# A change to a kernel

A Trainium2 kernel in raw Bass. Each change is traced through the code before it is run; then its result is given, and at the end why.

## The inputs

From the reference program:

~~~python
D_MODEL = 1024
BATCH = 1
SEQ = 1024
DEPTH = 1
CHUNK = 64
HEAD_DIM = 64
RWKV_HEADS = 8
D_RWKV = RWKV_HEADS * HEAD_DIM
SB_HEADS = 8
D_SB = SB_HEADS * HEAD_DIM
DECAY_LORA = 64
AAA_LORA = 64
GATE_LORA = 128
D_FF = 4 * D_MODEL
Q_BLOCK = 128
DEEPNORM_ALPHA = (2.0 * DEPTH) ** 0.25
DEEPNORM_BETA = (8.0 * DEPTH) ** -0.25
LN_EPS = 1e-5
ADALN_EPS = 1e-6
GN_EPS = 64e-5
RW_SIZES = (D_RWKV, D_RWKV, D_RWKV, DECAY_LORA, AAA_LORA, GATE_LORA)
REST_SIZES = (D_SB, D_SB, D_SB, D_MODEL, D_MODEL)
D_SHIFT = sum(RW_SIZES)
D_IN = D_SHIFT + sum(REST_SIZES)
kernel_name = 'rwkv7_stickbreaking_hybrid_deepnorm_adaln'
_drawn_inputs = setup_inputs
def setup_inputs(seed: int = 0) -> dict:
    key = jax.random.key(seed)
    ks = jax.random.split(key, 28)
    nrm = lambda i, shape, s: jax.random.normal(ks[i], shape, jnp.float32) * s
    L = DEPTH
    beta = DEEPNORM_BETA
    col_scale = jnp.concatenate([
        jnp.ones((2 * D_RWKV,), jnp.float32), jnp.full((D_RWKV,), beta, jnp.float32),
        jnp.ones((DECAY_LORA + AAA_LORA + GATE_LORA + 2 * D_SB,), jnp.float32),
        jnp.full((D_SB,), beta, jnp.float32), jnp.ones((2 * D_MODEL,), jnp.float32)])
    return {
        'x': nrm(0, (BATCH, SEQ, D_MODEL), 1.0),
        'c': nrm(1, (BATCH, D_MODEL), 1.0),
        'w_ada': nrm(2, (L, D_MODEL, 6 * D_MODEL), D_MODEL ** -0.5),
        'b_ada': nrm(3, (L, 6 * D_MODEL), 0.02),
        'w_in': nrm(4, (L, D_MODEL, D_IN), D_MODEL ** -0.5) * col_scale,
        'mu_shift': jax.random.uniform(ks[5], (L, D_SHIFT), jnp.float32),
        'rw_w0': jax.random.uniform(ks[6], (L, D_RWKV), jnp.float32, -6.0, 1.0),
        'rw_w2': nrm(7, (L, DECAY_LORA, D_RWKV), 0.1 * DECAY_LORA ** -0.5),
        'rw_a0': nrm(8, (L, D_RWKV), 0.5),
        'rw_a2': nrm(9, (L, AAA_LORA, D_RWKV), 0.5 * AAA_LORA ** -0.5),
        'rw_g2': nrm(10, (L, GATE_LORA, D_RWKV), GATE_LORA ** -0.5),
        'rw_kk': 0.85 + nrm(11, (L, D_RWKV), 0.05),
        'rw_ka': 1.0 + nrm(12, (L, D_RWKV), 0.05),
        'rw_rk': nrm(13, (L, RWKV_HEADS, HEAD_DIM), 0.1),
        'rw_gn_g': 1.0 + nrm(14, (L, D_RWKV), 0.05),
        'rw_gn_b': nrm(15, (L, D_RWKV), 0.02),
        'w_branch_a': nrm(16, (L, D_RWKV, D_MODEL), beta * D_RWKV ** -0.5),
        'w_branch_b': nrm(17, (L, D_SB, D_MODEL), beta * D_SB ** -0.5),
        'w_out': nrm(18, (L, D_MODEL, D_MODEL), beta * D_MODEL ** -0.5),
        'ln1_g': 1.0 + nrm(19, (L, D_MODEL), 0.05),
        'ln1_b': nrm(20, (L, D_MODEL), 0.02),
        'w_ff1': nrm(21, (L, D_MODEL, D_FF), beta * D_MODEL ** -0.5),
        'b_ff1': nrm(22, (L, D_FF), 0.02),
        'w_ff2': nrm(23, (L, D_FF, D_MODEL), beta * D_FF ** -0.5),
        'b_ff2': nrm(24, (L, D_MODEL), 0.02),
        'ln2_g': 1.0 + nrm(25, (L, D_MODEL), 0.05),
        'ln2_b': nrm(26, (L, D_MODEL), 0.02),
    }
def setup_inputs(seed=0):
    import zlib
    import numpy as np
    out = dict(_drawn_inputs(seed))
    spreads = {}
    factors = {'b_ada': 5.811,
     'rw_w2': 8.0,
     'rw_a0': 5.136,
     'rw_a2': 4.366,
     'rw_kk': 5.751,
     'rw_ka': 5.86,
     'rw_rk': 2.719,
     'rw_gn_g': 22.148,
     'rw_gn_b': 61.392,
     'ln1_b': 2.959,
     'b_ff1': 8.0,
     'b_ff2': 5.849,
     'ln2_b': 2.806}
    for name, (base, spread) in spreads.items():
        noise = np.random.default_rng([zlib.crc32(name.encode()), seed]).standard_normal(out[name].shape)
        drawn = base * np.exp(spread * noise) if base else spread * noise
        out[name] = __import__('jax').numpy.asarray(drawn.astype(out[name].dtype))
    for name, factor in factors.items():
        out[name] = (out[name] * factor).astype(out[name].dtype)
    return out
~~~

## The kernel

This version passes the check below. Parts that the changes do not touch are left out, as marked.

~~~python
from contextlib import ExitStack
import numpy as np
import concourse.bass as bass
from concourse import mybir
F32 = mybir.dt.float32
BF16 = mybir.dt.bfloat16
ALU = mybir.AluOpType
ACT = mybir.ActivationFunctionType
ds = bass.ds
P = 128
SEQ = 1024
D = 1024
KT = D // P
TT = SEQ // P
HALF = 512
DR = 512
PAIRS = DR // P
HD = 64
DFF = 4 * D
LORA_W, LORA_A, LORA_G = 64, 64, 128
D_SHIFT = 3 * DR + LORA_W + LORA_A + LORA_G
NSH = D_SHIFT // P
COL_Q, COL_K, COL_V = D_SHIFT, D_SHIFT + DR, D_SHIFT + 2 * DR
COL_GA, COL_GB = D_SHIFT + 3 * DR, D_SHIFT + 3 * DR + D
CH = 64
ALPHA = 2.0 ** 0.25
LN_EPS, ADALN_EPS, GN_EPS = 1e-5, 1e-6, 64e-5
DECAY = float(np.exp(-0.5))
EARLY_OUT = 4
ROWS = {}
_at = 0
for _name, _n in (("mu", NSH), ("w0", 8 * PAIRS), ("bff1", DFF // P), ("bada", 6 * KT)):
    ROWS[_name] = (_at, _n)
# ... lines 34 to 50 stand in the diff
    t[:, CT["misc"], 0] = i[:, 0] < HD
    t[:, CT["misc"], 1] = i[:, 0] >= HD
    t[:, CT["misc"], 2] = ADALN_EPS
# ... lines 54 to 59 stand in the diff
def credit(eng, sems):
    for s in sems:
        eng.sem_inc(s, 1)
class Turn:
    def __init__(self, p, dp, f, n):
# ... lines 65 to 87 left out
def weight_buffers(es, nc, tag, units):
    return [[es.enter_context(nc.sbuf_tensor(f"{tag}_{n}{u}", [P, KT, P], d)) for u in range(units)]
            for n, d in (("stage", F32), ("whi", BF16), ("wlo", BF16))]
def first_weights(nc, tag, buffers, source):
# ... lines 92 to 97 left out
    def split_hi(act, u):
        act.wait_ge(s_in[u], 16 * len(source(u, 0)))
        act.activation(hi[u][:], stage[u][:], ACT.Copy).then_inc(s_hi[u], 1)
# ... lines 101 to 106 left out
def split_stream(es, nc, tag, count, units, source, w_used, buffers=None):
# ... lines 108 to 112 left out
    def load_step(sp, i):
        col = i * P if isinstance(i, int) else sp.snap(i * P)
# ... lines 115 to 151 left out
ADA = {n: i * KT for i, n in enumerate(("sh1", "sc1", "g1", "sh2", "sc2", "g2"))}
ADA_PARTS = 6 * D // HALF
CPH = HALF // P
def phase_start(nc, g, a):
    with ExitStack() as es:
        sb = lambda n, s, d=F32: es.enter_context(nc.sbuf_tensor(n, s, d))
        psum = lambda n, w=HALF: es.enter_context(nc.psum_tensor(n, [P, w], F32))
        sem = lambda n: nc.alloc_semaphore(n)
        rows, crows = sb("rows", [P, P]), sb("crows", [KT, P])
# ... lines 161 to 181 left out
        NB = 4
# ... lines 183 to 232 left out
            pe.transpose(ps[0][:, 0:P], rows[:], g.tile("ident"))
# ... lines 234 to 244 left out
                    last = pe.transpose(h_ps[n % NB][:, j * P:(j + 1) * P], x[4 * h + j][:, kt * P:(kt + 1) * P], g.tile("ident"))
# ... lines 246 to 281 left out
        def _(act):
# ... lines 283 to 296 left out
            for n in range(NH):
# ... lines 298 to 303 left out
                act.activation(hf[n % NB][:], h_ps[n % NB], ACT.Identity, bias=g.ada[:, ADA["sh1"] + kt:ADA["sh1"] + kt + 1],
                               scale=g.ada[:, ADA["sc1"] + kt:ADA["sc1"] + kt + 1]).then_inc(s_hf, 1)
# ... lines 306 to 433 left out
def merge_source(a):
    w, wa, wb = (t[0].rearrange("(k p) n -> p k n", p=P) for t in (a["w_in"], a["w_branch_a"], a["w_branch_b"]))
# ... lines 436 to 443 left out
def phase_stick(nc, g, a):
    with ExitStack() as es:
        sem = lambda n: nc.alloc_semaphore(n)
        flat = lambda t: t.rearrange("p a n -> p (a n)")
# ... lines 448 to 451 left out
        o32, ahead = (es.enter_context(nc.sbuf_tensor(f"sb_{n}", [P, SEQ], F32)) for n in ("o32", "ahead"))
# ... lines 453 to 506 left out
            dve.tensor_copy(ahead[:, SEQ - P:SEQ], g.tile("ahead")).then_inc(s_zero, 1)
# ... lines 508 to 524 left out
        def _(pe):
# ... lines 526 to 542 left out
            def scores(n):
# ... lines 544 to 552 left out
                for b in range(0, nk, HALF):
                    b1 = min(nk, b + HALF)
                    for e in range(2):
                        rows = slice(HD * e, HD * e + HD)
# ... lines 557 to 568 left out
                                            g.tile("ident"))
# ... lines 570 to 606 left out
        def _(act):
# ... lines 608 to 634 left out
            def output(n):
# ... lines 636 to 639 left out
                act.activation(o32[:, i * P:(i + 1) * P], ops[:, n % 4 * P:(n % 4 + 1) * P], ACT.Copy).then_inc(s_o, 1)
                if i == LAST:
                    act.wait_ge(s_o, n + 1)
                    act.activation(g.c_hi[:, p + PAIRS, :], o32[:], ACT.Copy).then_inc(s_ohi, 1)
# ... lines 644 to 663 left out
def phase_recurrence(nc, g, a):
    with ExitStack() as es:
        sb = lambda n, s=(P, HALF): es.enter_context(nc.sbuf_tensor(f"rec_{n}", list(s), F32))
        bank = lambda n: es.enter_context(nc.psum_tensor(f"rw_{n}", [P, HALF], F32))
        NB, NT, NC, B = 8, 4, 8, 32
        TURNS = 2 * PAIRS
        wa_s, g_s = sb("wa_s"), sb("g_s")
        th, zgs = g.z[:, NSH - 2, :], g.z[:, NSH - 1, :]
        sg, av, cum, eN, kkr, tmp, k2 = (sb(n) for n in "sg av cum eN kkr tmp k2".split())
        eE, eI, w1, aN = sg, cum, sg, sb("aN")
        ar = [sb(f"ar{f}", (P, 2, HALF)) for f in range(2)]
        rk = [sb(f"rk{f}") for f in range(4)]
        wc = [sb(f"wc{f}", (P, NC)) for f in range(2)]
        bt, kt_, bh, kh = (sb(n) for n in "bt kt bh kh".split())
        kn, vn = (sb(n, (P, NT, P)) for n in "kn vn".split())
# ... lines 679 to 694 stand in the diff
        v_stage, v_hi, v_lo = value_weights(g)
        v = values(g)
        load_next, split_next, cut_next, _ = first_weights(nc, "sb", qk_buffers(g), qk_source(a))
        block = es.enter_context(nc.Block())
        c8 = lambda t: t[:].rearrange("p (c n) -> p c n", n=CH)
        q4 = lambda ps: ps[:].rearrange("p (j n) -> p j n", n=P)
        half4 = lambda ps, h: ps[:, h * 2 * P:(h + 1) * 2 * P].rearrange("p (j n) -> p j n", n=CH)
        flat = lambda t: t.rearrange("p b n -> p (b n)")
        at8 = ROWS["w0"][0]
        W0, A0, KK, KA, RK, GG, GB, OMKA = range(8)
        col = lambda t, n: g.cols[:, at8 + 8 * (t // 2) + n:at8 + 8 * (t // 2) + n + 1]
        tok = lambda t: slice(t % 2 * HALF, (t % 2 + 1) * HALF)
        zs = lambda off, t: g.z[:, off + t // 2, tok(t)]
        out_of = lambda c, t: c[:, t // 2, tok(t)]
        inside = lambda t: 0 <= t < TURNS
        def wait(eng, t, name, j=None):
            k = per_turn.get(name, 1)
            if t >= 0:
                eng.wait_ge(s[name], t * k + (k if j is None else j))
        @block.sync
        def _(sp):
            sp.dma_start(wa_s[0:LORA_W, :], a["rw_w2"][0]).then_inc(s["wa"], 16)
            sp.dma_start(wa_s[LORA_W:P, :], a["rw_a2"][0]).then_inc(s["wa"], 16)
            sp.dma_start(g_s[:], a["rw_g2"][0]).then_inc(s["gs"], 16)
            wait(sp, TURNS - 1, "rk")
            wait(sp, TURNS - 1, "RT")
# ... lines 721 to 724 left out
        def _(pool):
            def front(n):
                wait(pool, n, "cum")
                pool.tensor_tensor(sg[:], cum[:], sg[:], ALU.subtract).then_inc(s["cumE"], 1)
                wait(pool, n, "eN")
                wait(pool, n, "a")
                wait(pool, n - 1, "BT")
                pool.tensor_tensor(aN[:], av[:], eN[:], ALU.mult).then_inc(s["aN"], 1)
                wait(pool, n, "eE")
                wait(pool, n, "kkr")
                pool.tensor_tensor(w1[:], kkr[:], eE[:], ALU.mult).then_inc(s["w1"], 1)
                wait(pool, n, "eI")
                pool.tensor_tensor(ar[n % 2][:, 1, :], zs(0, n), eI[:], ALU.mult).then_inc(s["RT"], 1)
                wait(pool, n, "k2")
                wait(pool, n - 1, "M2")
                wait(pool, n - 1, "KhT")
                pool.tensor_tensor(kt_[:], k2[:], eN[:], ALU.mult).then_inc(s["KT"], 1)
# ... lines 742 to 758 left out
        def _(act):
            act.activation(th[0:LORA_W, :], th[0:LORA_W, :], ACT.Tanh).then_inc(s["th"], 1)
            act.activation(zgs, zgs, ACT.Sigmoid).then_inc(s["th"], 1)
            def keys(n):
                if not inside(n):
                    return
                wait(act, n - 1, "BT")
                wait(act, n - 1, "w1")
                act.activation(kkr[:], zs(4, n), ACT.Copy, scale=col(n, KK)).then_inc(s["kkr"], 1)
                wait(act, n - 1, "ss")
                act.activation(tmp[:], zs(4, n), ACT.Square, scale=col(n, KK)).then_inc(s["sq"], 1)
            def decay_rate(n):
                if not inside(n):
                    return
                wait(act, n - 1, "AT")
                wait(act, n, "lw")
                act.activation(sg[:], F[:], ACT.Sigmoid, bias=col(n, W0)).then_inc(s["sg"], 1)
            def learning_rate(n):
                if not inside(n):
                    return
# ... lines 779 to 785 stand in the diff
                wait(act, n - 1, "KT")
                wait(act, n, "cum")
                act.activation(eN[:], cum[:], ACT.Exp, scale=DECAY).then_inc(s["eN"], 1)
                wait(act, n, "cumE")
# ... lines 790 to 798 stand in the diff
            def state_maps(l):
# ... lines 800 to 807 stand in the diff
                if not inside(l):
                    return
                wait(act, l, "out")
                wait(act, l - 2, "var")
                for c2 in range(2):
                    act.activation(c8(ysb[l % 2])[:, c2::2, :], half4(HY[c2], 1), ACT.Copy).then_inc(s["ysb"], 1)
            def centred(l):
# ... lines 815 to 818 left out
                act.activation(yc[l % 2][:], TL[:], ACT.Copy).then_inc(s["yc"], 1)
            def squared(l):
# ... lines 821 to 823 left out
                act.activation(ysb[l % 2][:], TL[:], ACT.Square).then_inc(s["sqy"], 1)
            def deviation(l):
# ... lines 826 to 828 left out
                act.activation(ri[:], TL[:, 0:NB], ACT.Sqrt, bias=g.misc(4), scale=1.0 / HD).then_inc(s["sd"], 1)
            def high(ll):
                if not inside(ll):
                    return
                wait(act, ll, "y4")
                act.activation(out_of(g.c_hi, ll), yc[ll % 2][:], ACT.Copy).then_inc(s["yhi"], 1)
            def value_weight(kt):
                if kt == 0:
                    act.wait_ge(s["vw"], 16)
                act.activation(v_hi[:, kt, :], v_stage[:, kt, :], ACT.Copy).then_inc(s["vhi"], 1)
            def turn(t):
                f, n, l, ll, lll = t % 2, t + 1, t - 1, t - 2, t - 3
                wait(act, t, "M0")
# ... lines 842 to 872 stand in the diff
                if t == TURNS - 1:
                    for kt in range(KT):
                        value_weight(kt)
            act.wait_ge(s["th"], 2)
            decay_rate(0)
            keys(0)
            learning_rate(0)
# ... lines 880 to 883 left out
            def value(tt):
                act.wait_ge(s["vmm"], tt + 1)
                act.activation(v[tt // 4][:, :, tt % 4 * P:tt % 4 * P + P], (BAB + BCD)[tt % 4][:].rearrange("p (a n) -> p a n", n=P),
                               ACT.Copy).then_inc(s["vout"], 1)
# ... lines 888 to 904 left out
            high(end)
            split_next(act, 0)
            value(6)
            split_next(act, 1)
            value(7)
        @block.vector
# ... lines 911 to 919 stand in the diff
                if not inside(n):
                    return
                wait(dve, n, "sg")
                wait(dve, n - 1, "RT")
                dve.tensor_tensor_scan(cum[:], g.reset[:], sg[:], 0.0, ALU.mult, ALU.add).then_inc(s["cum"], 1)
            def keys(n):
                if not inside(n):
                    return
                wait(dve, n, "a")
                wait(dve, n - 1, "KT")
                dve.tensor_scalar(k2[:], av[:], col(n, KA), col(n, OMKA), ALU.mult, ALU.add).then_inc(s["t"], 1)
                wait(dve, n, "t")
                dve.tensor_tensor(k2[:], k2[:], zs(4, n), ALU.mult).then_inc(s["k2"], 1)
            def norms(n):
                if not inside(n):
                    return
                wait(dve, n, "ss")
                wait(dve, n - 1, "bc")
                dve.tensor_scalar(rn[:], F[:, 0:NB], 1e-24, None, ALU.max).then_inc(s["ssm"], 1)
                wait(dve, n, "ssm")
                dve.reciprocal(rn[:], rn[:]).then_inc(s["rn"], 1)
            def writes(n):
                if not inside(n):
                    return
                wait(dve, n, "aN")
                wait(dve, n - 1, "M0")
                wait(dve, n - 1, "BhT")
                dve.tensor_tensor(bt[:], kkr[:], aN[:], ALU.mult).then_inc(s["BT"], 1)
            def ends(n):
                if not inside(n):
                    return
                wait(dve, n, "eI")
                wait(dve, n - 2, "S")
                dve.tensor_copy(wc[n % 2][:], eI[:, CH - 1::CH]).then_inc(s["wc"], 1)
                wait(dve, n, "k2")
                dve.scalar_tensor_tensor(rk[n % 4][:], zs(0, n), col(n, RK), k2[:], ALU.mult, ALU.mult).then_inc(s["rk"], 1)
            def reads(n):
                if not inside(n):
                    return
                wait(dve, n, "bc")
                wait(dve, n, "w1")
                dve.scalar_tensor_tensor(ar[n % 2][:, 0, :], w1[:], -1.0, F[:], ALU.mult, ALU.mult).then_inc(s["AT"], 1)
            over_chunks = lambda t: wc[t % 2][:].unsqueeze(2).to_broadcast([P, NC, CH])
            def write_hats(t):
                wait(dve, t, "wc")
                wait(dve, t, "BT")
                wait(dve, t - 1, "bnT")
                dve.tensor_tensor(c8(bh), c8(bt), over_chunks(t), ALU.mult).then_inc(s["BhT"], 1)
            def key_hats(t):
                wait(dve, t, "KT")
                wait(dve, t - 1, "knT")
                dve.tensor_tensor(c8(kh), c8(kt_), over_chunks(t), ALU.mult).then_inc(s["KhT"], 1)
# ... lines 972 to 980 left out
            def state(l, c):
                if not inside(l):
                    return
                wait(dve, l, "ch", c + 1)
                if c == 0:
# ... lines 986 to 1000 stand in the diff
                wait(dve, l, "bo")
                dve.tensor_tensor(rk[l % 4][:], TL[:], zs(8, l), ALU.mult).then_inc(s["bv"], 1)
            def inverse_deviation(l):
                if not inside(l):
# ... lines 1005 to 1007 left out
            def normalised(ll):
                if not inside(ll):
                    return
                wait(dve, ll, "rb")
                wait(dve, ll, "yc")
                dve.tensor_tensor(yc[ll % 2][:], yc[ll % 2][:], TL[:], ALU.mult).then_inc(s["y1"], 1)
            def gained(ll):
                if not inside(ll):
                    return
                wait(dve, ll, "y1")
                dve.tensor_scalar(yc[ll % 2][:], yc[ll % 2][:], col(ll, GG), col(ll, GB), ALU.mult, ALU.add).then_inc(s["y2"], 1)
            def added(ll):
                if not inside(ll):
                    return
                wait(dve, ll, "y2")
                wait(dve, ll, "bv")
                dve.tensor_tensor(yc[ll % 2][:], yc[ll % 2][:], rk[ll % 4][:], ALU.add).then_inc(s["y3"], 1)
            def gated(ll):
                if not inside(ll):
                    return
                wait(dve, ll, "y3")
# ... lines 1029 to 1044 stand in the diff
                                  ALU.mult).then_inc(s["M2e"], 1)
# ... lines 1046 to 1088 stand in the diff
                wait(dve, t, "X21")
# ... lines 1090 to 1095 stand in the diff
                dve.tensor_copy(flat(PQ[:, 0:4, :]), BA[:]).then_inc(s["PQd"], 1)
            cumulate(0)
            keys(0)
            norms(0)
            writes(0)
            ends(0)
            reads(0)
# ... lines 1103 to 1109 stand in the diff
            state(end, 0)
            gained(end - 2)
            added(end - 2)
            gated(end - 2)
            for c in range(1, 3):
                state(end, c)
            bonus(end - 1)
            for c in range(3, 7):
                state(end, c)
# ... lines 1119 to 1123 left out
            gated(end - 1)
            bonus(end)
            inverse_deviation(end)
            normalised(end)
            gained(end)
            added(end)
            gated(end)
# ... lines 1131 to 1157 stand in the diff
            def spread(dst, small, done):
                for j in range(NT):
                    for e in range(2):
                        last = pe.matmul(dst[heads[e], j * P:(j + 1) * P], small[:, 2 * j + e:2 * j + e + 1].to_broadcast([P, HD]), ident,
                                         start=True, stop=True)
                last.then_inc(s[done], 1)
            def norms(n):
                if not inside(n):
                    return
                wait(pe, n, "rn")
                spread(F, rn, "bc")
            def chain(l, c):
                if not inside(l):
                    return
                if c == 0:
                    wait(pe, l, "S0")
                    wait(pe, l, "ge")
                    wait(pe, l, "HY")
                else:
                    wait(pe, l, "S", c)
                for e in range(2):
                    last = pe.matmul(HY[c % 2][heads[e], c // 2 * HD:(c // 2 + 1) * HD], gt[heads[e], c, :], st[heads[e], c, :], start=False, stop=True,
                                     skip_group_check=True)
                last.then_inc(s["ch"], 1)
            def outputs(l):
# ... lines 1183 to 1185 left out
                wait(pe, l, "ze")
                for c in range(NC):
                    at = (4 + c // 2) * CH
                    for e in range(2):
                        last = pe.matmul(HY[c % 2][heads[e], at:at + CH], st[heads[e], c, :], zt[heads[e], c * CH:(c + 1) * CH], start=False, stop=True,
                                         skip_group_check=True)
                last.then_inc(s["out"], 1)
            def centre(l):
                if not inside(l):
                    return
                wait(pe, l, "ysb")
                wait(pe, l, "bv")
                pe.matmul(TL[:], g.tile("cent"), ysb[l % 2][:], start=True, stop=True).then_inc(s["cen"], 1)
# ... lines 1199 to 1211 left out
            def gate(ll):
                if not inside(ll):
                    return
                pe.wait_ge(s["gs"], 16)
                wait(pe, ll, "y1")
                pe.matmul(TL[:], g_s[:, ll // 2 * P:(ll // 2 + 1) * P], zgs[:, tok(ll)], start=True, stop=True).then_inc(s["gm"], 1)
            def bonus(l):
                if not inside(l):
                    return
                wait(pe, l, "rk")
                wait(pe, l - 1, "y4")
                pe.matmul(TL[:], bones, rk[l % 4][:], start=True, stop=True).then_inc(s["bo"], 1)
# ... lines 1224 to 1234 left out
            def state_terms(l):
                if not inside(l):
                    return
                wait(pe, l - 1, "ysb")
# ... lines 1239 to 1248 left out
            def answer_terms(l):
# ... lines 1250 to 1257 left out
                for j in range(NT):
                    at = (4 + j) * CH
                    for e in range(2):
                        for c2 in range(2):
                            last = pe.matmul(HY[c2][heads[e], at:at + CH], PQ[rows2[c2], 4 * e + j, HD:P], W[l % 2][rows2[c2], 4 * e + j, 0, :],
                                             start=False, stop=False, skip_group_check=True)
                last.then_inc(s["HY"], 1)
            def natural(t, name, src, ps):
                for j in range(NT):
                    last = pe.transpose(ps[:, j * P:(j + 1) * P], src[:, j * P:(j + 1) * P], ident)
                last.then_inc(s[name + "T"], 1)
# ... lines 1269 to 1288 stand in the diff
                for name in ("BT", "AT", "RT"):
                    wait(pe, t, name)
                wait(pe, l, "PQa")
                wait(pe, l, "PQd")
                for j in range(NT):
                    for c2 in range(2):
                        at = (2 * j + c2) * CH
                        for e in range(2):
                            pe.matmul(BAB[e][rows2[c2], (4 + j) * CH:(5 + j) * CH], bt[heads[e], at:at + CH], ar[f][heads[e], 1, at:at + CH],
                                      start=True, stop=True)
                for j in range(NT):
                    for q in range(4):
                        at, h = (2 * j + q // 2) * CH, q % 2
                        for e in range(2):
                            reads = ar[f][heads[e], 0, at:at + CH].rearrange("p (x n) -> p x n", x=2)
                            if h:
                                reads = ar[f][heads[e], 0, at + B:at + CH].unsqueeze(1).to_broadcast([HD, 2, B])
                            last = pe.matmul(BAB[e][quads[q], j * CH:(j + 1) * CH].rearrange("p (x n) -> p x n", x=2),
                                             bt[heads[e], at + h * B:at + h * B + B], reads, start=True, stop=True)
# ... lines 1308 to 1329 stand in the diff
                        for e in range(2):
# ... lines 1331 to 1373 stand in the diff
                last.then_inc(s["T12"], 1)
                wait(pe, t, "bne")
                for e, j, b in blocks:
                    for c2 in range(2):
                        last = pe.matmul(BA[rows2[c2], b * HD:(b + 1) * HD], mk[f][rows2[c2], b, 0, :], vn[rows2[c2], j, heads[e]], start=True, stop=True)
# ... lines 1379 to 1381 left out
                for name in ("TTm", "T12e", "ane", "mve"):
                    wait(pe, t, name)
                for e in range(2):
                    for j in range(NT):
                        b = 4 * e + j
                        for c2 in range(2):
                            last = pe.matmul(BAB[e][rows2[c2], j * P:(j + 1) * P], T64[rows2[c2], b, :], rhs[rows2[c2], b, :], start=True, stop=True)
# ... lines 1389 to 1396 stand in the diff
                turn(t)
            end = TURNS - 1
            queries_maps(end)
            state_terms(end)
            answer_terms(end)
            steps = {1 + c: [lambda c=c: chain(end, c)] for c in range(NC)}
            steps[0] = [lambda: deviations(end - 2)]
            steps[1] += [lambda: gate(end - 2)]
# ... lines 1405 to 1415 left out
            for tt in range(TT):
                if tt == 2:
                    wait(pe, end, "ze")
                    wait(pe, end, "ge")
# ... lines 1420 to 1429 left out
def phase_merge(nc, g, a):
    with ExitStack() as es:
        sb = lambda n, s, d=F32: es.enter_context(nc.sbuf_tensor(f"mg_{n}", s, d))
# ... lines 1433 to 1436 left out
        ps = [es.enter_context(nc.psum_tensor(f"mg_ps{u}", [P, SEQ], F32)) for u in range(4)]
# ... lines 1438 to 1508 left out
def gate_rows(es, nc, g):
    diag = [es.enter_context(nc.sbuf_tensor(f"gr_diag{u}", [P, CPH, P], F32)) for u in range(2)]
    ps = [es.enter_context(nc.psum_tensor(f"gr_ps{u}", [P, HALF], F32)) for u in range(2)]
# ... lines 1512 to 1518 left out
            dve.tensor_tensor(diag[x % 2][:], g.tile("ident").unsqueeze(1).to_broadcast([P, CPH, P]),
                              g.ada[:, at:at + CPH].unsqueeze(2).to_broadcast([P, CPH, P]), ALU.mult).then_inc(s_diag, 1)
# ... lines 1521 to 1537 left out
def phase_out(nc, g, a):
    with ExitStack() as es:
        sb = lambda n, s=(P, D), d=F32: es.enter_context(nc.sbuf_tensor(f"ou_{n}", list(s), d))
# ... lines 1541 to 1551 left out
        diagonals, spread, store, (s_row, rows) = gate_rows(es, nc, g)
        block = es.enter_context(nc.Block())
        whi, wlo = g.c_hi, g.c_lo
        w1 = a["w_ff1"][0].rearrange("(k p) n -> p k n", p=P)
        load_next, split_next, cut_next, next_ready = first_weights(nc, "ff1", ff_buffers(g), lambda u, i: [(slice(0, KT), w1[:, :, u * P:(u + 1) * P])])
        row = lambda t: t.p * (2 * P) + (2 * t.dp + t.f) * P
        tok = lambda t: ds(row(t), P)
        tile = lambda t: g.x1[:, ds(t.p * 2 + (2 * t.dp + t.f), 1), :].rearrange("p a n -> p (a n)")
        def wait(eng, t, name, k=1, j=None):
            if t is not None:
                eng.wait_ge(s[name], t.count(k, k if j is None else j))
# ... lines 1563 to 1578 left out
        def _(act):
# ... lines 1580 to 1582 left out
            def piece(t):
# ... lines 1584 to 1587 left out
                for kt in range(KT):
                    act.activation(hf[:, kt, :], turned[:, kt * P:(kt + 1) * P], ACT.Identity,
                                   bias=g.ada[:, ADA["sh2"] + kt:ADA["sh2"] + kt + 1],
                                   scale=g.ada[:, ADA["sc2"] + kt:ADA["sc2"] + kt + 1]).then_inc(s["hf"], 1)
# ... lines 1592 to 1629 left out
        def _(dve):
# ... lines 1631 to 1642 left out
            def scale(t, x):
# ... lines 1644 to 1672 left out
                dve.tensor_tensor(y[t.f][:], y[t.f][:], vec[:, 1, :], ALU.add).then_inc(s["bias"], 1)
# ... lines 1674 to 1694 left out
                    last = pe.transpose(turned[:, kt * P:(kt + 1) * P], yn[t.f][:, kt * P:(kt + 1) * P], g.tile("ident"))
# ... lines 1696 to 1719 left out
def ff_weights(nc, g, a):
    ff = Net()
    w1 = a["w_ff1"][0].rearrange("(k p) n -> p k n", p=P)
# ... lines 1723 to 1736 left out
def phase_mlp(nc, g, a, out):
    with ExitStack() as es:
        sb = lambda n, s, d=F32: es.enter_context(nc.sbuf_tensor(f"ff_{n}", s, d))
# ... lines 1740 to 1914 left out
def setup(nc, es):
    g = Net()
    sb = lambda n, s, d=F32: es.enter_context(nc.sbuf_tensor(n, s, d))
    g.const = sb("const", [P, len(CT), P])
    g.tile = lambda n: g.const[:, CT[n], :]
    g.misc = lambda n: g.const[:, CT["misc"], n:n + 1]
# ... lines 1921 to 1930 left out
def build(nc, a, out):
    with ExitStack() as es:
# ... lines 1933 to 1939 left out
        with ExitStack() as both:
# ... lines 1941 to 1947 left out
            g.ps = [es.enter_context(nc.psum_tensor(f"tokens_ps{u}", [P, D], F32)) for u in range(2)]
# ... lines 1949 to 1966 left out
~~~

## The check

Each version is built for the chip and then run in the instruction-level simulator with its race detector on. The run must end, and the outputs must be finite and agree with the reference within bounds. A version can fail by a data race, a semaphore race, a deadlock, NaN or inf, wrong values, a read of memory that it has not written, or a refusal by the build. The simulator fills memory that was never written with NaN and refuses most reads of bytes that still belong to an earlier tile.

## Change 1, to the kernel above

~~~diff
--- before.py
+++ after.py
@@ -34,17 +34,16 @@
     _at += _n
 ROWS["c"] = (P, KT)
 PAIR_ROWS = ("w0", "a0", "kk", "ka", "rk", "gng", "gnb")
-CT = {n: i for i, n in enumerate(("ident", "causal", "small", "small2", "bones", "cent", "ahead", "misc"))}
+CT = {n: i for i, n in enumerate(("ident", "causal", "small", "levels", "bones", "cent", "ahead", "misc"))}
 def constants():
     i, j = np.meshgrid(np.arange(P), np.arange(P), indexing="ij")
     t = np.zeros((P, len(CT), P), np.float32)
     t[:, CT["ident"]] = i == j
     t[:, CT["causal"]] = np.where(j < CH, i % CH < j % CH, i % CH <= j % CH)
     row, col, which = i % 32, j % 32, j // 32
-    lower = lambda s: (row // (2 * s) == col // (2 * s)) & (row % (2 * s) >= s) & (col % (2 * s) < s)
-    t[:, CT["small"]] = np.select([which == 0, which == 1, which == 2, which == 3],
-                                  [(row // 2 == col // 2) & (row < col), lower(2), lower(4), lower(8)])
-    t[:, CT["small2"]] = np.select([which == 0, which == 1], [lower(16), row == col], 0)
+    upper = lambda s: (row // (2 * s) == col // (2 * s)) & (row % (2 * s) < s) & (col % (2 * s) >= s)
+    t[:, CT["small"]] = np.select([which == 0, which == 1], [upper(1), row == col], 0)
+    t[:, CT["levels"]] = np.select([which == k for k in range(4)], [upper(2 << k) for k in range(4)])
     t[:, CT["bones"]] = i // HD == j // HD
     t[:, CT["cent"]] = (i == j) - (i // HD == j // HD) / np.float32(HD)
     t[:, CT["ahead"]] = j >= i
@@ -54,6 +53,7 @@
     t[:, CT["misc"], 3] = LN_EPS
     t[:, CT["misc"], 4] = GN_EPS
     t[:, CT["misc"], 5] = i[:, 0] % CH < CH // 2
+    t[:, CT["misc"], 6] = i[:, 0] % CH >= CH // 2
     reset = np.ones((P, HALF), np.float32)
     reset[:, ::CH] = 0
     return t, reset
@@ -679,16 +679,16 @@
         rn, ri = (sb(n, (P, NB)) for n in "rn ri".split())
         W, mk = ([c[:, at:at + 2, :].rearrange("p a n -> p (a n)").bitcast(F32).rearrange("p (b x n) -> p b x n", x=2, n=CH)
                   for at in (PAIRS, PAIRS + 2)] for c in (g.c_hi, g.c_lo))
-        NTs, tt0 = sb("NTs", (P, NB, 2 * B)), sb("tt0", (P, NB, B))
+        NTx, NTm = sb("NTx", (P, NB, B)), sb("NTm", (P, NB, 4, B))
         X, TTs, Ts, T64 = sb("X", (P, NB, B)), sb("TT", (P, NB, B)), sb("T", (P, NB, B)), sb("T64", (P, NB, CH))
         rhs, PQ = sb("rhs", (P, NB, P)), sb("PQ", (P, NB, P))
         gt, st = sb("gt", (P, NC, HD)), sb("st", (P, NC + 1, HD))
         zt, ysb, yc = sb("zt"), [sb(f"ysb{f}") for f in range(2)], [sb(f"yc{f}") for f in range(2)]
         BA, BB, BC, BD, F, TL, HY0, HY1 = (bank(n) for n in "main0 main1 inv invx front tail state0 state1".split())
         BAB, BCD, HY = (BA, BB), (BC, BD), (HY0, HY1)
-        per_turn = {"pp": 2, "M1e": 2, "NTe": 2, "M2e": 2, "ze": 2, "ge": 2, "ysb": 2, "PQ": 2, "TTe": 5, "Te": 5, "X": 4, "Xe": 4, "TX": 4,
+        per_turn = {"pp": 2, "M1e": 2, "NTe": 2, "NTm": 2, "M2e": 2, "TTm": 2, "T12e": 2, "ze": 2, "ge": 2, "ysb": 2, "PQ": 2, "TTe": 4, "Te": 5, "X": 4, "Xe": 4, "TX": 4,
                     "ch": NC, "S": NC}
-        names = ("wa gs th kkr sq lw sg la a cum cumE eN eE eI t k2 aN ss ssm rn bc w1 AT RT BT KT wc rk BhT KhT M0 pp TT0 M1e NTe init TTe Te "
+        names = ("wa gs th kkr sq lw sg la a cum cumE eN eE eI t k2 aN ss ssm rn bc w1 AT RT BT KT wc rk BhT KhT M0 pp TT0 M1e NTe NTm TTe Te "
                  "M2 M2e X Xe TX X21 X21e TTm T12 T12e vnT vne knT kne bnT bne anT ane mv mve PQ PQa PQd ZG ze ge HY S0 ch S out ysb cen yc sqy "
                  "var sd ri rb y1 y2 bo bv gm y3 y4 yhi ylo vw vhi vlo vmm vout").split()
         s = {n: nc.alloc_semaphore(f"rws_{n}") for n in names}
@@ -779,7 +779,7 @@
                 wait(act, n - 1, "k2")
                 wait(act, n - 1, "aN")
                 wait(act, n, "la")
-                act.activation(av[:], F[:], ACT.Sigmoid, bias=col(n, A0)).then_inc(s["a"], 1)
+                act.activation(av[:], BC[:], ACT.Sigmoid, bias=col(n, A0)).then_inc(s["a"], 1)
             def decays(n):
                 if not inside(n):
                     return
@@ -790,9 +790,9 @@
                 act.activation(eE[:], sg[:], ACT.Exp, scale=-DECAY).then_inc(s["eE"], 1)
                 wait(act, n, "eN")
                 act.activation(eI[:], cum[:], ACT.Exp, scale=-DECAY).then_inc(s["eI"], 1)
-            def inverse(t, k):
-                wait(act, t, *(("TX", k) if k else ("init",)))
-                act.activation(flat(TTs[:]), BC[:, 0:2 * P], ACT.Copy).then_inc(s["TTe"], 1)
+            def correction(t, k):
+                wait(act, t, "X", k + 1)
+                act.activation(flat(X[:]), BD[:, 0:2 * P], ACT.Copy).then_inc(s["Xe"], 1)
             def natural(t, name, dst, ps):
                 wait(act, t, name + "T")
                 act.activation(dst, ps, ACT.Copy).then_inc(s[name + "e"], 1)
@@ -800,8 +800,8 @@
                 if not inside(l):
                     return
                 wait(act, l, "ZG")
-                for c2 in (1, 0):
-                    if c2 == 0:
+                for c2 in range(2):
+                    if c2:
                         wait(act, l, "ze", 1)
                     act.activation(gt[:, c2::2, :], q4(BCD[c2])[:, :, HD:P], ACT.Copy).then_inc(s["ge"], 1)
             def answers(l):
@@ -842,31 +842,31 @@
                 for e in (1, 0):
                     if e == 0:
                         wait(act, t, "pp", 1)
-                    act.activation(flat(NTs[:, 4 * e:4 * e + 4, :]), BAB[e][:, 0:2 * P], ACT.Copy).then_inc(s["NTe"], 1)
+                    act.activation(NTx[:, 4 * e:4 * e + 4, :], half4(BAB[e], 0)[:, :, B:CH], ACT.Copy).then_inc(s["NTe"], 1)
                 state_maps(l)
                 deviation(lll)
-                inverse(t, 0)
+                correction(t, 0)
                 decay_rate(n)
+                learning_rate(n)
+                correction(t, 1)
                 keys(n)
-                inverse(t, 1)
-                learning_rate(n)
-                inverse(t, 2)
+                natural(t, "vn", flat(vn[:]), BA[:])
+                correction(t, 2)
                 decays(n)
-                inverse(t, 3)
-                natural(t, "vn", flat(vn[:]), BA[:])
                 natural(t, "kn", flat(kn[:]), BB[:])
-                high(lll)
-                inverse(t, 4)
+                correction(t, 3)
+                natural(t, "bn", W[f][:, :, 1, :].rearrange("p (e j) n -> p j e n", e=2), q4(BA).rearrange("p j (e n) -> p j e n", e=2))
+                natural(t, "an", rhs[:, :, 0:HD].rearrange("p (e j) n -> p j e n", e=2), q4(BB).rearrange("p j (e n) -> p j e n", e=2))
                 wait(act, t, "TTe")
                 act.activation(T64[:, :, 0:B], TTs[:], ACT.Copy, scale=g.misc(5)).then_inc(s["TTm"], 1)
-                natural(t, "bn", W[f][:, :, 1, :].rearrange("p (e j) n -> p j e n", e=2), q4(BA).rearrange("p j (e n) -> p j e n", e=2))
-                natural(t, "an", rhs[:, :, 0:HD].rearrange("p (e j) n -> p j e n", e=2), q4(BB).rearrange("p j (e n) -> p j e n", e=2))
+                act.activation(T64[:, :, B:CH], TTs[:], ACT.Copy, scale=g.misc(6)).then_inc(s["TTm"], 1)
                 centred(ll)
                 wait(act, t, "T12")
-                act.activation(T64[:, :, B:CH], BC[:, 0:2 * P].rearrange("p (b n) -> p b n", n=B), ACT.Copy).then_inc(s["T12e"], 1)
+                act.activation(T64[0:B, :, B:CH], BC[0:B, 0:2 * P].rearrange("p (b n) -> p b n", n=B), ACT.Copy).then_inc(s["T12e"], 1)
                 wait(act, t, "mv")
                 act.activation(rhs[:, :, HD:P], BA[:].rearrange("p (b n) -> p b n", n=HD), ACT.Copy).then_inc(s["mve"], 1)
                 squared(ll)
+                high(lll)
                 answers(l)
                 wait(act, t, "PQ", 2)
                 act.activation(flat(PQ[:, 4:8, :]), BB[:], ACT.Copy).then_inc(s["PQa"], 1)
@@ -911,9 +911,8 @@
         def _(dve):
             small = lambda x: g.tile("small")[:, x * B:(x + 1) * B]
             over = lambda m, k: m.unsqueeze(1).to_broadcast([P, k, m.shape[-1]])
-            sum32 = lambda x: g.tile("small2")[:, x * B:(x + 1) * B]
-            m16, eye = sum32(0), sum32(1)
-            levels = (small(1), small(2), small(3), m16)
+            eye = small(1)
+            levels = g.const[:, CT["levels"], :].rearrange("p (k n) -> p k n", n=B).unsqueeze(1).to_broadcast([P, NT, 4, B])
             strict, incl = (g.tile("causal")[:, x * CH:(x + 1) * CH] for x in range(2))
             causal = g.tile("causal").rearrange("p (x n) -> p x n", n=CH).unsqueeze(1).to_broadcast([P, NT, 2, CH])
             def cumulate(n):
@@ -986,15 +985,14 @@
                     wait(dve, l, "S0")
                 dve.scalar_tensor_tensor(st[:, c + 1, :], st[:, c, :], wc[l % 2][:, c:c + 1], HY[c % 2][:, c // 2 * HD:(c // 2 + 1) * HD],
                                          ALU.mult, ALU.add).then_inc(s["S"], 1)
-            def queries(l):
+            def queries(l, c2):
                 if not inside(l):
                     return
                 wait(dve, l, "ZG")
-                for c2 in range(2):
-                    if c2:
-                        wait(dve, l, "ge", 1)
-                    dve.tensor_tensor(c8(zt)[:, c2::2, :], q4(BCD[c2])[:, :, 0:HD], ar[l % 2][:, 1, :].rearrange("p (c n) -> p c n", n=CH)[:, c2::2, :],
-                                      ALU.add).then_inc(s["ze"], 1)
+                if c2 == 0:
+                    wait(dve, l, "ge", 1)
+                dve.tensor_tensor(c8(zt)[:, c2::2, :], q4(BCD[c2])[:, :, 0:HD], ar[l % 2][:, 1, :].rearrange("p (c n) -> p c n", n=CH)[:, c2::2, :],
+                                  ALU.add).then_inc(s["ze"], 1)
             def bonus(l):
                 if not inside(l):
                     return
@@ -1029,16 +1027,11 @@
                 wait(dve, ll, "gm")
                 dve.tensor_tensor(yc[ll % 2][:], yc[ll % 2][:], TL[:], ALU.mult).then_inc(s["y4"], 1)
             def inverse(t, k):
-                if k == 0:
-                    wait(dve, t, "init")
-                    dve.tensor_copy(flat(Ts[:]), BD[:, 2 * P:4 * P]).then_inc(s["Te"], 1)
-                else:
-                    wait(dve, t, "TX", k)
-                    wait(dve, t, "Te", k)
-                    dve.tensor_tensor(flat(Ts[:]), BD[:, 2 * P:4 * P], flat(Ts[:]), ALU.add).then_inc(s["Te"], 1)
-            def correction(t, k):
-                wait(dve, t, "X", k + 1)
-                dve.tensor_tensor(X[:], BD[:, 0:2 * P].rearrange("p (b n) -> p b n", n=B), over(levels[k], NB), ALU.mult).then_inc(s["Xe"], 1)
+                wait(dve, t, "TX", k + 1)
+                wait(dve, t, "Te", k + 1)
+                dve.tensor_tensor(flat(Ts[:]), BD[:, 2 * P:4 * P], flat(Ts[:]), ALU.add).then_inc(s["Te"], 1)
+                wait(dve, t, "Te", k + 2)
+                dve.transpose(flat(TTs[:]), flat(Ts[:])).then_inc(s["TTe"], 1)
             def reads_of_keys(t, e):
                 wait(dve, t, "M2")
                 dve.tensor_tensor(mk[t % 2][:, 4 * e:4 * e + 4, :, :], BAB[e][:].rearrange("p (j x n) -> p j x n", x=2, n=CH), causal,
@@ -1046,43 +1039,45 @@
             def turn(t):
                 f, n, l, ll, lll = t % 2, t + 1, t - 1, t - 2, t - 3
                 wait(dve, t, "M0")
+                wait(dve, l, "TTm")
                 for e in range(2):
                     if e:
                         wait(dve, t, "NTe", 1)
-                    dve.tensor_tensor(tt0[:, 4 * e:4 * e + 4, :], half4(BAB[e], 0)[:, :, 0:B], over(small(0), NT), ALU.mult).then_inc(s["pp"], 1)
+                    dve.tensor_tensor(TTs[:, 4 * e:4 * e + 4, :], half4(BAB[e], 0)[:, :, 0:B], over(small(0), NT), ALU.mult).then_inc(s["pp"], 1)
                 wait(dve, t, "pp")
-                dve.tensor_tensor(tt0[:], tt0[:], over(eye, NB), ALU.add).then_inc(s["TT0"], 1)
-                queries(l)
+                dve.tensor_tensor(TTs[:], TTs[:], over(eye, NB), ALU.add).then_inc(s["TT0"], 1)
+                wait(dve, t, "TT0")
+                dve.transpose(flat(Ts[:]), flat(TTs[:])).then_inc(s["Te"], 1)
+                queries(l, 1)
                 wait(dve, t, "NTe")
+                for e in range(2):
+                    dve.tensor_tensor(NTm[:, 4 * e:4 * e + 4, :, :], half4(BAB[e], 0)[:, :, 0:B].unsqueeze(2).to_broadcast([P, NT, 4, B]), levels,
+                                      ALU.mult).then_inc(s["NTm"], 1)
+                queries(l, 0)
                 for e in range(2):
                     dve.tensor_tensor(W[f][:, 4 * e:4 * e + 4, 0, :], half4(BAB[e], 1), over(incl, NT), ALU.mult).then_inc(s["M1e"], 1)
                 inverse_deviation(lll)
                 state0(l)
+                write_hats(t)
                 inverse(t, 0)
-                write_hats(t)
-                correction(t, 0)
                 reads_of_keys(t, 0)
                 reads_of_keys(t, 1)
-                inverse(t, 1)
                 state(l, 0)
                 key_hats(t)
-                correction(t, 1)
                 state(l, 1)
+                normalised(lll)
+                inverse(t, 1)
+                state(l, 2)
                 cumulate(n)
-                inverse(t, 2)
-                state(l, 2)
-                normalised(lll)
-                correction(t, 2)
-                state(l, 3)
                 gained(lll)
                 added(lll)
+                state(l, 3)
+                inverse(t, 2)
+                gated(lll)
+                state(l, 4)
+                keys(n)
+                state(l, 5)
                 inverse(t, 3)
-                state(l, 4)
-                gated(lll)
-                correction(t, 3)
-                state(l, 5)
-                keys(n)
-                inverse(t, 4)
                 state(l, 6)
                 bonus(ll)
                 norms(n)
@@ -1090,6 +1085,9 @@
                 dve.tensor_copy(flat(X[:]), BD[:, 0:2 * P]).then_inc(s["X21e"], 1)
                 state(l, 7)
                 writes(n)
+                wait(dve, t, "T12")
+                wait(dve, t, "TTm")
+                dve.tensor_copy(T64[CH:CH + B, :, B:CH], BC[CH:CH + B, 0:2 * P].rearrange("p (b n) -> p b n", n=B)).then_inc(s["T12e"], 1)
                 ends(n)
                 reads(n)
                 wait(dve, t, "PQ", 1)
@@ -1103,7 +1101,8 @@
             for t in range(TURNS):
                 turn(t)
             end = TURNS - 1
-            queries(end)
+            queries(end, 1)
+            queries(end, 0)
             state0(end)
             inverse_deviation(end - 2)
             normalised(end - 2)
@@ -1131,27 +1130,24 @@
         @block.tensor
         def _(pe):
             ident, bones = g.tile("ident"), g.tile("bones")
-            eye = lambda rows: g.tile("small2")[rows, B:2 * B]
             quads = [slice(B * q, B * q + B) for q in range(4)]
             rows2 = [slice(CH * c2, CH * c2 + CH) for c2 in range(2)]
             heads = rows2
             blocks = [(e, j, 4 * e + j) for j in range(NT) for e in range(2)]
-            def decay_logits(n):
+            def logits(n):
                 if not inside(n):
                     return
                 pe.wait_ge(s["wa"], 32)
                 wait(pe, n - 1, "AT")
+                wait(pe, n - 2, "ze")
+                wait(pe, n - 2, "ge")
                 pe.matmul(F[:], wa_s[0:LORA_W, n // 2 * P:(n // 2 + 1) * P], th[0:LORA_W, tok(n)], start=True, stop=True).then_inc(s["lw"], 1)
-            def rate_logits(n):
-                if not inside(n):
-                    return
-                wait(pe, n, "sg")
-                pe.matmul(F[:], wa_s[LORA_W:P, n // 2 * P:(n // 2 + 1) * P], th[LORA_W:P, tok(n)], start=True, stop=True).then_inc(s["la"], 1)
+                pe.matmul(BC[:], wa_s[LORA_W:P, n // 2 * P:(n // 2 + 1) * P], th[LORA_W:P, tok(n)], start=True, stop=True).then_inc(s["la"], 1)
             def squares(n):
                 if not inside(n):
                     return
                 wait(pe, n, "sq")
-                wait(pe, n, "a")
+                wait(pe, n, "sg")
                 for j in range(NT):
                     last = pe.matmul(F[:, 2 * j:2 * j + 2], tmp[:, j * P:(j + 1) * P], g.const[:, CT["misc"], 0:2], start=True, stop=True)
                 last.then_inc(s["ss"], 1)
@@ -1269,20 +1265,20 @@
             def correction(t, k):
                 wait(pe, t, "Te", k + 1)
                 if k == 0:
-                    wait(pe, t, "NTe")
+                    wait(pe, t, "NTm")
+                    wait(pe, t - 1, "ze", 1)
+                    wait(pe, t - 1, "ge")
                 for e, j, b in blocks:
                     for q in quads:
-                        last = pe.matmul(BD[q, b * B:(b + 1) * B], NTs[q, b, 0:B], Ts[q, b, :], start=True, stop=True)
+                        last = pe.matmul(BD[q, b * B:(b + 1) * B], NTm[q, b, k, :], Ts[q, b, :], start=True, stop=True)
                 last.then_inc(s["X"], 1)
             def corrected(t, k):
-                wait(pe, t, "TTe", k + 1)
                 wait(pe, t, "Xe", k + 1)
+                if k:
+                    wait(pe, t, "TTe", k)
                 for e, j, b in blocks:
                     for q in quads:
-                        pe.matmul(BD[q, (NB + b) * B:(NB + b + 1) * B], TTs[q, b, :], X[q, b, :], start=True, stop=True)
-                for e, j, b in blocks:
-                    for q in quads:
-                        last = pe.matmul(BC[q, b * B:(b + 1) * B], X[q, b, :], TTs[q, b, :], start=False, stop=True, skip_group_check=True)
+                        last = pe.matmul(BD[q, (NB + b) * B:(NB + b + 1) * B], TTs[q, b, :], X[q, b, :], start=True, stop=True)
                 last.then_inc(s["TX"], 1)
             def turn(t):
                 f, n, l, ll, lll = t % 2, t + 1, t - 1, t - 2, t - 3
@@ -1308,22 +1304,13 @@
                 last.then_inc(s["M0"], 1)
                 queries_maps(l)
                 state_terms(l)
-                wait(pe, t, "TT0")
-                wait(pe, l, "ze")
-                wait(pe, l, "ge")
-                for q in quads:
-                    pe.matmul(BC[q, 0:2 * P], eye(q), flat(tt0[q, :, :]), start=True, stop=True)
-                for e, j, b in blocks:
-                    for q in quads:
-                        last = pe.matmul(BD[q, (NB + b) * B:(NB + b + 1) * B], tt0[q, b, :], eye(q), start=True, stop=True)
-                last.then_inc(s["init"], 1)
                 answer_terms(l)
-                decay_logits(n)
                 correction(t, 0)
+                logits(n)
+                corrected(t, 0)
                 wait(pe, t, "KT")
-                wait(pe, t, "pp")
-                wait(pe, t, "M1e")
-                wait(pe, t, "NTe")
+                for name in ("pp", "M1e", "NTe"):
+                    wait(pe, t, name)
                 for j in range(NT):
                     for c2 in range(2):
                         at = (2 * j + c2) * CH
@@ -1331,43 +1318,43 @@
                             last = pe.matmul(BAB[e][rows2[c2], j * P:(j + 1) * P].rearrange("p (x n) -> p x n", x=2), kt_[heads[e], at:at + CH],
                                              ar[f][heads[e], :, at:at + CH], start=True, stop=True)
                 last.then_inc(s["M2"], 1)
-                corrected(t, 0)
                 chain(l, 0)
+                correction(t, 1)
                 deviations(lll)
-                correction(t, 1)
                 chain(l, 1)
-                rate_logits(n)
                 corrected(t, 1)
-                chain(l, 2)
-                gate(lll)
-                correction(t, 2)
-                chain(l, 3)
                 wait(pe, t, "M2e")
                 natural(t, "vn", zs(8, t), BA)
+                chain(l, 2)
+                correction(t, 2)
+                gate(lll)
+                chain(l, 3)
+                corrected(t, 2)
                 wait(pe, t, "KhT")
                 natural(t, "kn", kh, BB)
-                corrected(t, 2)
                 chain(l, 4)
+                correction(t, 3)
                 squares(n)
-                correction(t, 3)
-                chain(l, 5)
-                bonus(ll)
-                corrected(t, 3)
-                chain(l, 6)
                 wait(pe, t, "BhT")
                 wait(pe, t, "vne")
                 natural(t, "bn", bh, BA)
+                chain(l, 5)
+                corrected(t, 3)
+                bonus(ll)
                 wait(pe, t, "kne")
                 natural(t, "an", ar[f][:, 0, :], BB)
+                chain(l, 6)
                 wait(pe, t, "Te")
                 for e, j, b in blocks:
                     for q in (0, 2):
-                        last = pe.matmul(BD[quads[q + 1], b * B:(b + 1) * B], NTs[quads[q], b, B:2 * B], Ts[quads[q], b, :], start=True, stop=True)
+                        last = pe.matmul(BD[quads[q + 1], b * B:(b + 1) * B], NTx[quads[q], b, :], Ts[quads[q], b, :], start=True, stop=True)
                 last.then_inc(s["X21"], 1)
                 chain(l, 7)
                 centre(ll)
                 wait(pe, t, "X21e")
                 wait(pe, t, "TTe")
+                if inside(n):
+                    wait(pe, n, "a")
                 for e, j, b in blocks:
                     for q in (1, 3):
                         last = pe.matmul(BC[quads[q - 1], b * B:(b + 1) * B], X[quads[q], b, :], TTs[quads[q], b, :], start=True, stop=True)
@@ -1389,8 +1376,7 @@
                     last.then_inc(s["PQ"], 1)
                 variance(ll)
             pe.wait_ge(s["th"], 2)
-            decay_logits(0)
-            rate_logits(0)
+            logits(0)
             squares(0)
             norms(0)
             for t in range(TURNS):
~~~

### Trace

1. Hunks in order.
- Constants: `small2` becomes `levels`; masks turn from `lower` to `upper`; `misc` gets column 6.
- Buffers: `NTs` and `tt0` become `NTx` and `NTm`. `NTm`, `TTm` and `T12e` count 2 per turn, `TTe` 4; `init` goes.
- ACT: `av` reads `BC`; `correction` copies `BD` to `X`; `state_maps` takes `BC` first; `turn` is reordered, with a second `TTm` write and a partial `T12e`; `high` moves.
- DVE: `levels` view, `queries(l, c2)`, `inverse` with `dve.transpose`, `NTm` products, its own `T12e` copy, new order.
- PE: `logits` writes `F` and `BC`; `squares` waits on `sg`; `correction` and `corrected` change; the initial block goes; T12 waits on `a`.

2. Does the algebra hold? M0 puts bt rows against read columns, so the diagonal block is upper. `upper(1)` plus `eye` gives TT, and the 32x32 block transpose gives T. `NTm[q, b, k, :]` holds masks `upper(2)`, `upper(4)`, `upper(8)`, `upper(16)`, since `2 << k` is 2, 4, 8, 16. Used as lhsT it becomes the lower level, so X = N_k T, and `TTs` as lhsT gives T X. Masking before the product equals the old post-product mask at these levels: T is block diagonal at size s, so N_k T stays inside the level's rectangle. Values agree.

3. Is `T64` complete? `misc(5)` keeps quadrants 0 and 2 in columns 0:32; `misc(6)` keeps quadrants 1 and 3 in 32:64. T12 fills `T64[0:B, :, B:CH]` on ACT and `T64[CH:CH + B, :, B:CH]` on DVE. Quadrants 1 and 3 of columns 0:32 are zero. PE waits for `TTm` and `T12e` at 2(t+1), so all four writes have completed.

4. Do the `Te` counts fit? The first transpose gives 1. `inverse` k=0..3 waits for TX k+1 and Te k+1, then gives k+2, ending at 5. It waits for k+2 before its transpose, closing the same-engine read after write. At k=3, PE's full `Te` wait is 5 and `TTe` is 4. At t=0, `corrected(t, 0)` has no `TTe` wait, but Xe 1 follows X 1, which follows Te 1 and hence TT0.

5. Can old readers of `TTs` or `Ts` be overtaken? Turn t starts with `wait(dve, l, "TTm")` at 2t, covering both ACT reads. DVE waited for T12 in turn l, covering PE's read. `Ts` was read by X21, which DVE also waited for. At k≥1, TX k+1 was issued behind `TTe` k, so the preceding transpose is done before `Ts` changes. In turn 7 the same waits hold.

6. `X` changes writer: ACT writes Xe 1..4, DVE writes X21e. PE waits for Te k+1 before X k+1, and Te k+1 follows TX k, so reads of the preceding X are over. X21 follows Te 5. The next turn's Xe 1 is behind ACT's wait for T12, which waited for X21e. Ordered.

7. Bank `BD`: `queries(l, 1)` reads it first and gives ze 1; ACT's second `state_maps` copy waits for that ze 1. PE at correction 0 waits for `ze` at 2(t-1)+1 and both `ge`. `corrected` waits for Xe, and the next correction for Te. No two engines share it.

8. Bank `BC`: ACT's ge 1 comes first, then `queries(l, 0)` after it. `logits(n)` waits for ze and ge of n-2 = l in full. T12 waits for `a` of n, closing the ACT read of `la`. At t=0, la(1) follows M0(0), whose BT needs aN and hence a(0). At t=7 no logits are issued and the `inside(n)` guard skips `a`. The T12 readers use quadrant 0 on ACT and 2 on DVE; the Trainium skill's PSUM page says different quadrants of one bank may be accessed together.

9. `BAB`: NTm also reads it, yet M2 names only pp, M1e and NTe. PE waited for NTm in `correction(t, 0)` first. ACT's NTe handshake with pp is unchanged, and DVE waits for both NTe before the NTm reads. `F`: `lw` waits for AT of n-1, squares for sg. Fine.

10. Deadlock? In a middle turn, PE runs X1, logits, TX1, M2, chain 0, X2, deviations, chain 1, TX2. DVE reaches `inverse(t, 0)` after hats, then M2e, state 0 and 1, `normalised`, `inverse(t, 1)`: each has its PE producer earlier. TX3 needs ACT's vn copy, already transposed. Chain 4 needs S4 behind `cumulate(n)`, satisfied by sg. Gate precedes `gated`. TX4 needs ACT's decays and kn; `cumE` needs cum only. X21 and T12 follow `inverse(t, 3)` and X21e. DVE's T12 wait follows `writes(n)`, which needs aN. Closed, apart from the pool's omitted lines around `high(lll)`; that copy already came after decays.

11. `T12e` has two incrementing engines. Its consumer asks for the full 2(t+1), and neither turn t+1 increment can occur until PE has passed that wait and issued its next T12. No foreign increment meets it.

12. The ACT write `T64[0:B, :, B:CH]` overlaps the preceding ACT write of `T64[:, :, B:CH]`. Does anything order them? T12 does not wait for TTm, so only ACT's queue stands between, with `centred(ll)` in the middle once ll≥0. The Trainium skill's PSUM page calls the ScalarE queue strict FIFO; its VectorE page warns of same-engine reads after writes, including a ScalarE accumulator output read back. This is a write after a write with no read of the bytes, and T12 also has a PE round trip. Values come out right in queue order; whether the detector wants a semaphore is not shown, and the wait on `eN` before `eI` hints at caution. This remains the open risk.

13. Legality and space: the 4-D NTm operands have three free dimensions, as `causal` has; only one input is PSUM. Transpose is fp32 in SBUF with both dimensions multiples of 32. Growth is 5 KiB minus 3 KiB, 2 KiB per partition.

14. Weighed: every cross-engine handoff closes. The riskiest new access is ACT's overlapping `T64` write, closed by ACT queue order alone. The forecast is a pass, with a data-race report as the main alternative.

Verdict before the run: it passes the check (chance of passing: 66 in 100).

### Result

The version failed with a data race.

~~~text
RaceCondition: Single-core race (core 0)
WRITE(rec_T64) without proper synchronization with prior op WRITE(rec_T64) which is Activation instruction #89, but this WRITE is only synchronized with Activation instructions through #85.
Prior Instruction I-1108 : ACT Activation out=[dt.float32@rec_T64_set+32:[[512, 128], [64, 8], [1, 32]]] in=[dt.float32@rec_TT_set:[[256, 128], [1, 256]], 0, dt.float32@const_set+902:[[1024, 128], [1, 1]], 0] func=ActivationFunctionType.Copy  update:S[rws_TTm]++1
Current Instruction I-1110 : ACT Activation wait:S[rws_T12]>=1 out=[dt.float32@rec_T64_set+32:[[512, 32], [64, 8], [1, 32]]] in=[dt.float32@rw_inv_set:[[512, 32], [1, 256]], 0, 1, 0] func=ActivationFunctionType.Copy  update:S[rws_T12e]++1
~~~

## Trying a fix

Step 12 found it. I-1108 is the second `TTm` write, `T64[:, :, B:CH]` on all 128 partitions; I-1110 rewrites partitions 0 to 31 after waiting only for `T12` at 1. Activation is synchronized through #85, short of #89. The `T12e` copy needs a wait for both `TTm` increments, as its DVE counterpart has.

~~~diff
--- before.py
+++ after.py
@@ -863,4 +863,5 @@
                 centred(ll)
                 wait(act, t, "T12")
+                wait(act, t, "TTm")
                 act.activation(T64[0:B, :, B:CH], BC[0:B, 0:2 * P].rearrange("p (b n) -> p b n", n=B), ACT.Copy).then_inc(s["T12e"], 1)
                 wait(act, t, "mv")
~~~

With `TTm` at 2 per turn, the added wait asks for 2(t+1), so both masked copies have completed before the `T12` result replaces partitions 0 to 31. Both increments come earlier in the same ACT turn, so no deadlock can arise, and no space is added. The remaining risk is a later race or wrong value that the first report hid, perhaps around the moved `high(lll)` or the shared `BC` bank; the printed handoffs otherwise close, so a pass is more likely. Chance of passing: 77 in 100.

The patched version passed the check.

The run confirms that the wait on `TTm` removes the reported race and that no later failure was hidden behind it; the patched version was not run on a chip. The patch cures the fault, with a real completion order between two overlapping writes. It asks for both increments because the overlapping write makes the second one; a count one lower would show only the copy to columns 0 to 31, which `T12e` does not write. It keeps all of the change, and the printed code shows no other place to mend.

## Why change 1 failed

An ACT write to bytes that an earlier ACT write covers has to be ordered by a completion that ACT has waited for; a later place on the same queue does not count. The rule comes from the race report. In the passing kernel `TTm` wrote `T64[:, :, 0:B]` and `T12e` wrote `T64[:, :, B:CH]`, which are disjoint, so no wait was needed.

If the zeroing write landed last, it would erase the T12 block in quadrant 0. That was not run on a chip. The Trainium skill's PSUM page gives ScalarE a strict FIFO queue, and its VectorE page measures a same-engine read after a write without a semaphore as unsafe.

The trace in hindsight. Step 12 found the exact pair of writes, then let it go with "Values come out right in queue order" and "whether the detector wants a semaphore is not shown". It leaned on queue order where a completion was needed. Its added support, "T12 also has a PE round trip", gives no protection: PE's waits before T12 do not name this turn's `TTm`. Step 3's "all four writes have completed" holds for PE's read but gives no order between the overlapping writes.

The printed code showed the need. The new DVE copy of the other block has `wait(dve, t, "TTm")` beside its T12 wait, and the ACT copy had none; the patched version gives it one. ACT also waits on its own increment elsewhere, as in `act.wait_ge(s_o, n + 1)`. Step 14 then called the access "closed by ACT queue order alone", which the check does not accept as closing it. The space count of step 13, 5 KiB minus 3 KiB, holds.

To carry over. When a change widens a write so that it overlaps a later write of the same engine, look for a wait on the first write's completion semaphore. A round trip through another engine helps only if it depends on the completion of that first write or of a later instruction of the same engine; here it reached only #85.
